# A change to a kernel

A Trainium2 kernel in Tile. Each change is traced through the code before it is run; then its result is given, and at the end why.

## The inputs

From the reference program:

~~~python
D_MODEL = 1024
BATCH = 1
SEQ = 2048
DEPTH = 2
DEC_BATCH = 8
DEC_SEQ = 16
PAST_LEN = 1024
CHUNK = 64
N_MIXERS = 2
N_S5 = (DEPTH + 1) // 2
N_GDN = DEPTH // 2
EPS = 1e-6
S5_WIDTH = D_MODEL
S5_GROUP = 16
S5_GROUPS = S5_WIDTH // S5_GROUP
S5_STATE = 64
GDN_DK = 128
GDN_DV = 128
GDN_QK_HEADS = D_MODEL // 256
GDN_V_HEADS = 2 * GDN_QK_HEADS
GDN_QK_WIDTH = GDN_QK_HEADS * GDN_DK
GDN_V_WIDTH = GDN_V_HEADS * GDN_DV
GDN_CONV = 4
GDN_CONV_CH = 2 * GDN_QK_WIDTH + GDN_V_WIDTH
GDN_IN = GDN_CONV_CH + GDN_V_WIDTH + 2 * GDN_V_HEADS
kernel_name = "s5_gdn_hybrid_stream_step"
F32 = jnp.float32
_drawn_inputs = setup_inputs
def setup_inputs(seed: int = 0) -> dict:
    key = jax.random.key(seed)
    ks = iter(jax.random.split(key, 40))
    def nrm(shape, s):
        return jax.random.normal(next(ks), shape, F32) * s
    def unif(shape, lo, hi):
        return jax.random.uniform(next(ks), shape, F32, minval=lo, maxval=hi)
    D, E, G, P = D_MODEL, S5_WIDTH, S5_GROUPS, S5_STATE
    lam_im = jnp.broadcast_to(jnp.pi * jnp.arange(P, dtype=F32), (N_S5, G, P))
    dt = jnp.exp(unif((N_GDN, GDN_V_HEADS), math.log(1e-3), math.log(1e-1)))
    return {
        "x_prompt": nrm((BATCH, SEQ, D), 1.0),
        "x_sample": nrm((DEC_BATCH, DEC_SEQ, D), 1.0),
        "c_prompt": nrm((BATCH, D), 1.0),
        "c_sample": nrm((DEC_BATCH, D), 1.0),
        "state_s5_re": nrm((N_S5, DEC_BATCH, G, P), 0.1),
        "state_s5_im": nrm((N_S5, DEC_BATCH, G, P), 0.1),
        "state_gdn": nrm((N_GDN, DEC_BATCH, GDN_V_HEADS, GDN_DK, GDN_DV), 0.1),
        "state_gdn_conv": nrm((N_GDN, DEC_BATCH, GDN_CONV - 1, GDN_CONV_CH), 1.0),
        "norm_g": 1.0 + nrm((DEPTH, D), 0.02),
        "w_ada": nrm((DEPTH, D, 3 * D), 0.5 * D ** -0.5),
        "b_ada": nrm((DEPTH, 3 * D), 0.02),
        "s5_w_in": nrm((N_S5, D, 2 * E), D ** -0.5),
        "s5_log_step": unif((N_S5, G), math.log(1e-3), math.log(1e-1)),
        "s5_lambda_re": -0.5 + nrm((N_S5, G, P), 0.01),
        "s5_lambda_im": lam_im + nrm((N_S5, G, P), 0.01),
        "s5_b_re": nrm((N_S5, G, P, S5_GROUP), (2 * S5_GROUP) ** -0.5),
        "s5_b_im": nrm((N_S5, G, P, S5_GROUP), (2 * S5_GROUP) ** -0.5),
        "s5_c_re": nrm((N_S5, G, S5_GROUP, P), 0.5),
        "s5_c_im": nrm((N_S5, G, S5_GROUP, P), 0.5),
        "s5_d": nrm((N_S5, E), 1.0),
        "s5_w_glu": nrm((N_S5, E, E), E ** -0.5),
        "s5_b_glu": nrm((N_S5, E), 0.02),
        "s5_w_out": nrm((N_S5, E, D), E ** -0.5),
        "gdn_w_in": nrm((N_GDN, D, GDN_IN), D ** -0.5),
        "gdn_conv_w": nrm((N_GDN, GDN_CONV, GDN_CONV_CH), 0.5),
        "gdn_a_log": jnp.log(unif((N_GDN, GDN_V_HEADS), 1.0, 16.0)),
        "gdn_dt_bias": dt + jnp.log(-jnp.expm1(-dt)),
        "gdn_norm_g": 1.0 + nrm((N_GDN, GDN_DV), 0.02),
        "gdn_w_out": nrm((N_GDN, GDN_V_WIDTH, D), GDN_V_WIDTH ** -0.5),
        "final_g": 1.0 + nrm((D,), 0.02),
    }
def setup_inputs(seed=0):
    import zlib
    import numpy as np
    out = dict(_drawn_inputs(seed))
    spreads = {}
    factors = {'s5_lambda_re': 10.687, 's5_b_glu': 57.365, 'gdn_norm_g': 28.315, 'final_g': 8.354}
    for name, (base, spread) in spreads.items():
        noise = np.random.default_rng([zlib.crc32(name.encode()), seed]).standard_normal(out[name].shape)
        drawn = base * np.exp(spread * noise) if base else spread * noise
        out[name] = __import__('jax').numpy.asarray(drawn.astype(out[name].dtype))
    for name, factor in factors.items():
        out[name] = (out[name] * factor).astype(out[name].dtype)
    return out
~~~

## The kernel

This version passes the check below. Parts that the changes do not touch are left out, as marked.

~~~python
import math
from contextlib import ExitStack
import numpy as np
import concourse.bass as bass
import concourse.tile as tile
from concourse import mybir
from concourse._compat import with_exitstack
from concourse.masks import make_identity
F32 = mybir.dt.float32
F32R = mybir.dt.float32r
I32 = mybir.dt.int32
AF = mybir.ActivationFunctionType
ALU = mybir.AluOpType
PSUM = bass.MemoryType.PSUM
DRAM = bass.MemoryType.DRAM
P = 128
# ... lines 17 to 34 left out
def bc(ap, axis, n):
    a = ap.unsqueeze(axis)
    shape = list(a.shape)
    shape[axis] = n
    return a.broadcast_to(shape)
# ... lines 40 to 42 left out
def kernel_body(ctx: ExitStack, tc: tile.TileContext, I, O, upto="Z"):
# ... lines 44 to 57 left out
    T, V, S, G, SY = (Engine(e) for e in (nc.tensor, nc.vector, nc.scalar, nc.gpsimd, nc.sync))
# ... lines 59 to 108 left out
    def load_w(hi, lo, src, raw, after=(), E=V):
# ... lines 110 to 136 left out
        V.tensor_scalar(p, r, cf[8], cf[7], op0=ALU.mult, op1=ALU.add)
# ... lines 138 to 141 left out
        V.tensor_scalar(ki, ki, 127, None, op0=ALU.add)
        V.tensor_scalar(ki, ki, 23, None, op0=ALU.logical_shift_left)
        V.scalar_tensor_tensor(out, p, 1.0, ki.bitcast(F32), op0=ALU.add, op1=ALU.mult)
    def ada_steps(gi, pool, pps, mpool, mtag):
        c0, acc = gi * 2048, []
        def step(k):
# ... lines 148 to 156 left out
            for j in range(4):
                T.matmul(ps[32 * j:32 * j + 32, :], lhsT=cs[:, k, :], rhs=wt[j],
                         start=(k == 0), stop=(k == KC - 1), tile_position=(0, 32 * j))
# ... lines 160 to 171 left out
        return [lambda k=k: step(k) for k in range(KC)] + [finish]
# ... lines 173 to 192 left out
    with ExitStack() as pa:
        xp = pa.enter_context(tc.tile_pool(reuse_waits="tile", name="xp", bufs=3))
        sst = pa.enter_context(tc.tile_pool(reuse_waits="tile", name="sst", bufs=1))
# ... lines 196 to 215 left out
        def norm_r(acc, r=None, fold=False):
            ps = psn.tile([P, NCH], F32, tag="ms", name="ms")
            if fold:
                V.tensor_add(acc[:, 0], acc[:, 0], acc[:, 1])
            for hf in range(1 if fold else 2):
                T.matmul(ps, lhsT=onesd, rhs=acc[:, hf], start=(hf == 0), stop=(fold or hf == 1))
# ... lines 222 to 228 left out
        def norm_x(xt, fold=False):
            return norm_mul(xt, norm_r(norm_sq(xt), fold=fold))
# ... lines 231 to 255 left out
        fold = sst.tile([P, 9], F32, name="fold")
        V.tensor_add(fold, ident[:, 0:9], ident[:, 32:41])
        V.tensor_add(fold, fold, ident[:, 64:73])
        V.tensor_add(fold, fold, ident[:, 96:105])
# ... lines 260 to 286 left out
        def first_mod(k, wt):
            for kc in range(KC):
                j = kc % 4
                T.matmul(psm[32 * j:32 * j + 32, 0:256], lhsT=cs[:, kc, :], rhs=wt[kc // 4][:, j].rearrange("p w n -> p (w n)"),
                         start=(kc < 4), stop=(kc >= 4), tile_position=(0, 32 * j))
# ... lines 292 to 294 left out
        def first_scale(k, mA):
            psc = psn.tile([P, 2, 16], F32, tag="ms", name=f"psc{k}")
            for w in range(2):
                T.matmul(psc[:, w, 0:9], lhsT=mA[:, w * P:w * P + P], rhs=fold, start=True, stop=True)
# ... lines 299 to 317 left out
        for hf in range(2):
            SY.dma_start(xcur[:, 4 * hf:4 * hf + 4], I["xT"][512 * hf:512 * hf + 512, 0:NCH].rearrange("(k p) n -> p k n", p=P))
        wt, raws = load_mod(0), [load_raw(0), load_raw(1)]
        T.ordered = V.ordered = S.ordered = True
# ... lines 322 to 364 left out
        after = [V.last]
        T.ordered = V.ordered = S.ordered = False
# ... lines 367 to 377 left out
        for j, (q0, add) in enumerate(((0.25, math.pi / 2), (0.0, 0.0))):
# ... lines 379 to 436 left out
        def s5_tables(part):
            prs = slice(part * 4, part * 4 + 4)
            sp = sst.tile([P, 2, SPW], F32, tag="sp", name=f"sp{part}")
            pw = sp[:, :, PWO:BBO].rearrange("p b (l r n) -> p r b l n", l=2, r=3)
            pi, pr = pw[:, 0], pw[:, 1]
            pt1 = sst.tile([P, 2, 2, 4], F32, tag="pt1", name="pt1")
            pt2 = sst.tile([P, 2, 2, 4], F32, tag="pt2", name="pt2")
            G.memset(pr[:, :, :, 0], 1.0)
            G.memset(pi[:, :, :, 0], 0.0)
            for h, d in ((0, pr), (1, pi)):
                G.tensor_copy(d[:, :, :, 1], abar[:, h, prs].rearrange("p (b l) -> p b l", b=2))
            n = 1
            while n < 8:
                cmul(pr[:, :, :, n + 1:2 * n + 1], pi[:, :, :, n + 1:2 * n + 1],
                     pr[:, :, :, 1:n + 1], pi[:, :, :, 1:n + 1],
                     pr[:, :, :, n:n + 1].broadcast_to([P, 2, 2, n]),
                     pi[:, :, :, n:n + 1].broadcast_to([P, 2, 2, n]),
                     pt1[:, :, :, 0:n], pt2[:, :, :, 0:n], E=G)
                n *= 2
            G.tensor_scalar(pw[:, 2], pi, -1.0, None, op0=ALU.mult)
            E = nc.gpsimd if part else SY
            bb = sst.tile([P, 2, 4, 16], F32, tag="bb", name=f"bb{part}")
            for i in range(2):
                E.dma_start(bb[:, i], I["bN"][:, i, prs])
                E.dma_start(sp[:, :, CCO + 32 * i:CCO + 32 * i + 32], I["cN"][:, i, prs].rearrange("p (b l) c -> p b (l c)", b=2))
            tb = sst.tile([P, 4, 16], F32, tag="tb", name="tb")
            tb2 = sst.tile([P, 4, 16], F32, tag="tb2", name="tb2")
            ov = sp[:, :, BBO:BDO].rearrange("p b (r l c) -> p r b l c", r=2, l=2)
            for r, (x, y, op) in enumerate(((0, 1, ALU.subtract), (1, 0, ALU.add))):
                G.tensor_mul(tb, bb[:, x], bc(nr[:, prs], 2, 16))
                G.tensor_mul(tb2, bb[:, y], bc(ni[:, prs], 2, 16))
                G.tensor_tensor(ov[:, r], tb.rearrange("p (b l) c -> p b l c", b=2),
                                tb2.rearrange("p (b l) c -> p b l c", b=2), op=op)
            G.memset(sp[:, :, BDO:CCO], 0.0)
            bv = sp[:, :, BBO:BDO].rearrange("p b (q c) -> p b q c", c=16)
            dv = sp[:, :, BDO:CCO].rearrange("p b (q g c) -> p b q g c", g=2, c=16)
            for g2 in range(2):
                ln = slice(64 * g2, 64 * g2 + 64)
                G.tensor_copy(dv[ln, :, :, g2], bv[ln])
            for i in range(2):
                nc.gpsimd.dma_start(sp_d[2 * part + i], sp[:, i])
        def rot_table(part):
            prs = slice(2 * part, 2 * part + 2)
            tw = rtp.tile([P, 2, 2, SEG], F32, tag="tw", name=f"tw{part}")
            q1 = rtp.tile([P, 2, 64], F32, tag="q1", name="q1")
            q2 = rtp.tile([P, 2, 64], F32, tag="q2", name="q2")
            V.tensor_copy(tw[:, :, :, 0], gk[:, :, 0, prs].rearrange("p r g -> p g r"))
            for lv in range(7):
                n = 1 << lv
                cmul(tw[:, :, 0, n:2 * n], tw[:, :, 1, n:2 * n], tw[:, :, 0, 0:n], tw[:, :, 1, 0:n],
                     bc(gk[:, 0, lv, prs], 2, n), bc(gk[:, 1, lv, prs], 2, n),
                     q1[:, :, 0:n], q2[:, :, 0:n], E=V)
            nc.scalar.dma_start(tw_d[part], tw)
        ada = ada_steps(1, wr, psa, sp1, "sq") + ada_steps(2, wr, psa, sp1, "sq")
        for j in range(8):
            hh, hl = hcur
            T.ordered = j == 1
            for cb in range(8):
                if cb == 4:
                    if j < 7:
                        hcur = apply_mod(j + 1, xnext) if j else hnext
                    V.ordered = S.ordered = j == 0
                    if j < 6:
                        xn, xl = load_x(j + 2)
                        if j == 0:
                            xnext = norm_x(xn)
                    V.ordered = S.ordered = False
                    s5_tables(j)
                    SY.ordered = False
                    with later(after):
                        for i in range(3 * j, min(3 * j + 3, 16)):
                            rot_table(i)
                if j > 0:
                    ps = psd4.tile([P, NCH], F32, tag="d", name=f"pd{j}_{cb}")
# ... lines 511 to 517 stand in the diff
        wz_hi, wz_lo = pairs(wp, "wz")
        for cb in range(8):
            with tc.issue_after(xl):
                load_w(wz_hi[cb], wz_lo[cb], col_block(I["w_in0"], 8 + cb),
                       wr.tile([P, KC, P], F32, tag="r", name=f"wr1_{cb}"))
    if upto == "A":
        return dict(u_d=u_d, h0_d=h0_d, sp_d=sp_d, tw_d=tw_d)
    zst = {"n": 0}
    hp = pab.enter_context(tc.tile_pool(reuse_waits="tile", name="hpz", bufs=3))
    def load_h0(j):
        hh, hl = [], []
        for hf in range(2):
            xt = xz.tile([P, 4, NCH], F32, tag="x", name=f"hz{j}_{hf}")
            nc.sync.dma_start(xt, h0_d[j][512 * hf:512 * hf + 512].rearrange("(k p) n -> p k n", p=P))
            a, b = split_x(f"z{j}", xt, hf)
            hh, hl = hh + a, hl + b
        return hh, hl
    def z_block():
        j, cb = divmod(zst["n"], 8)
        zst["n"] += 1
        if cb == 0:
            zst["cur"] = zst.pop("next")
        if cb == 2 and j < 7:
            zst["next"] = load_h0(j + 1)
        hh, hl = zst["cur"]
        ps = psd.tile([P, NCH], F32, tag="d", name=f"pdz{j}_{cb}")
        mm3(ps, ks(wz_hi[cb]), ks(wz_lo[cb]), hh, hl)
        o = ev.tile([P, NCH], F32, tag="o", name=f"evz{j}_{cb}")
        S.copy(o, ps)
        nc.scalar.dma_start(z_d[j][cb], o)
    with ExitStack() as pb:
        ps5 = pb.enter_context(ExitStack())
        b2 = ps5.enter_context(tc.tile_pool(reuse_waits="tile", name="b2", bufs=2))
        b1 = ps5.enter_context(tc.tile_pool(reuse_waits="tile", name="b1", bufs=1))
        b3 = ps5.enter_context(tc.tile_pool(reuse_waits="tile", name="b3", bufs=3))
        ps_t = pb.enter_context(tc.tile_pool(reuse_waits="tile", name="ps_t", bufs=1, space=PSUM))
        ps_b = pb.enter_context(tc.tile_pool(reuse_waits="tile", name="ps_b", bufs=1, space=PSUM))
        ps_y = pb.enter_context(tc.tile_pool(reuse_waits="tile", name="ps_y", bufs=2, space=PSUM))
        stN = b1.tile([P, 32, 2, 8], F32, name="stN")
        nc.sync.dma_start(stN, I["stN"])
        ax = b1.tile([P, 32, 2, 8], F32, name="ax")
        ar_, ai_ = bc(a8[:, 0], 2, 8), bc(a8[:, 1], 2, 8)
        def advance(dst, src):
            axt = b1.tile([P, 32, 8], F32, tag="abtt", name="axt")
            G.tensor_mul(dst[:, :, 0], src[:, :, 0], ar_)
            G.tensor_mul(axt, src[:, :, 1], ai_)
            G.tensor_sub(dst[:, :, 0], dst[:, :, 0], axt)
            G.tensor_mul(dst[:, :, 1], src[:, :, 0], ai_)
            G.tensor_mul(axt, src[:, :, 1], ar_)
            G.tensor_add(dst[:, :, 1], dst[:, :, 1], axt)
        advance(ax, stN)
        fsp = b1.tile([P, 32, 2], F32, name="fsp")
        bs = b1.tile([P, 32, 2, 8, 2], F32, name="bs")
        fe = b1.tile([P, 2, 32, 2], F32, name="fe")
        def s5_setup(b):
            sp = b3.tile([P, SPW], F32, tag="sp", bufs=2, name=f"sp_{b}")
            nc.sync.dma_start(sp, sp_d[b])
            pw = sp[:, PWO:BBO].rearrange("p (l r n) -> p l r n", l=2, r=3)
            bbv = sp[:, BBO:BDO].rearrange("p (r l c) -> p r l c", r=2, l=2)
            bdv = sp[:, BDO:CCO].rearrange("p (r l m) -> p r l m", r=2, l=2)
            ccv = sp[:, CCO:SPW].rearrange("p (r l c) -> p r l c", r=2, l=2)
            abt = b1.tile([P, 2, 2, 8, 16], F32, tag="abt", name=f"abt{b}")
            tt = b1.tile([P, 2, 2, 9, 16], F32, tag="tt", name=f"abtt{b}")
            for l in range(2):
                V.tensor_mul(abt[:, l], bc(bc(bbv[:, 0, l], 1, 8), 1, 2), bc(pw[:, l, 0:2, 0:8], 3, 16))
                V.tensor_mul(tt[:, l, :, 0:8], bc(bc(bbv[:, 1, l], 1, 8), 1, 2), bc(pw[:, l, 1:3, 0:8], 3, 16))
            V.tensor_add(abt.rearrange("p l r n c -> p (l r) (n c)"), abt.rearrange("p l r n c -> p (l r) (n c)"),
                         tt.rearrange("p l r n c -> p (l r) (n c)")[:, :, 0:128])
            ab = b2.tile([P, 4, P], F32, tag="ab", name=f"ab{b}")
            pt = ps_t.tile([P, 4, P], F32, tag="t", name=f"abT{b}")
            for q in range(4):
                T.transpose(pt[:, q, :], abt[:, q // 2, q % 2].rearrange("p n c -> p (n c)"), ident)
            S.copy(ab, pt)
            ca = b3.tile([P, 2, 2, 9, 16], F32, tag="ca", bufs=2, name=f"ca{b}")
# ... lines 592 to 600 left out
            for l in range(2):
                for r in range(2):
                    T.matmul(pk[32 * l:32 * l + 32, :], lhsT=bdv[:, r, l],
                             rhs=ca[:, l, r, 0:8, :].rearrange("p n c -> p (n c)"), start=(r == 0), stop=(r == 1),
                             tile_position=(0, 32 * l))
# ... lines 606 to 621 left out
        def s5_main(b, u, tw, ca, ab, toe):
            prs = slice(2 * b, 2 * b + 2)
# ... lines 624 to 631 left out
            for pl in range(2):
                pb_ = ps_b.tile([P, 2, 512], F32, tag="b", name=f"pb{b}_{pl}")
                for ri in range(2):
                    for g2 in range(2):
                        T.matmul(pb_[64 * g2:64 * g2 + 64, ri, 0:NCH], lhsT=ab[:, 2 * pl + 1 - ri, 64 * g2:64 * g2 + 64],
                                 rhs=u[:, 2 * pl + g2], start=True, stop=True, tile_position=(0, 64 * g2))
# ... lines 638 to 669 left out
            for pl in range(2):
# ... lines 671 to 674 left out
                for r in range(2):
                    for wi, xi in ((0, 0), (0, 1), (1, 0)):
                        for i in range(2):
                            ln = slice(64 * i, 64 * i + 64)
                            i_ = T.matmul(pys[i], lhsT=ca[wi][ln, pl, r], rhs=xs[xi][ln, pl, r],
                                          start=False, stop=(r == 1 and wi == 1), tile_position=(64 * i, 0))
# ... lines 681 to 687 left out
        par = s5_setup(0)
        ld = s5_load(0)
        for b in range(16):
            nxt = (s5_load(b + 1), s5_setup(b + 1)) if b < 15 else None
            ends = s5_main(b, *ld, *par)
            if nxt:
                ld, par = nxt
# ... lines 695 to 715 left out
    with ExitStack() as px:
# ... lines 717 to 720 left out
        py = px.enter_context(ExitStack())
# ... lines 722 to 727 left out
        def rpool(es, nm, bufs):
            return es.enter_context(tc.tile_pool(reuse_waits="tile", name=nm, bufs=bufs, side="right"))
# ... lines 730 to 735 left out
        CG = (slice(0, 128), slice(128, 224), slice(224, NCH))
# ... lines 737 to 741 left out
        def split_h(h, s0, sn, src, E):
            for g in range(3):
                hv, lv = (slots(t, g)[:, s0:s0 + sn] for t in h)
                S.copy(hv, src[:, :, CG[g]])
                E.tensor_sub(lv, src[:, :, CG[g]], hv.bitcast(F32))
        def load_h(k, E=V):
            rows = slice(k * P, (k + 1) * P)
            parts = []
            if k in (1, 4):
                for s0, sn in ((2, 2), (4, 2), (6, 2), (1, 1)) if k == 1 else ((2, 3), (5, 3), (1, 1)):
                    if sn < 3:
                        xk = d3.tile([P, 2, NCH], F32, tag="ac", name=f"xk{k}_{s0}")[:, 0:sn]
                    else:
                        xk = wst.tile([P, 3, NCH], F32, tag="wh" if s0 == 2 else "wl", name=f"xk{k}_{s0}")
                    nc.sync.dma_start(xk, h_d[1][rows] if s0 == 1 else h_d[0][rows, s0 - 2:s0 - 2 + sn])
                    parts.append((s0, sn, xk))
            else:
# ... lines 759 to 762 left out
                nc.sync.dma_start(xk[:, 1:7], h_d[0][rows])
                nc.sync.dma_start(xk[:, 0:1], h_d[1][rows])
                parts.append((1, 7, xk))
            def split(h):
                for s0, sn, src in parts:
                    split_h(h, s0, sn, src, E)
            return split
        def c_load(j, after=()):
# ... lines 771 to 802 left out
        for j in range(8):
# ... lines 804 to 828 left out
            else:
                py.close()
                pc.close()
                cst2 = ctx.enter_context(tc.tile_pool(reuse_waits="tile", name="cst2", bufs=1, side="right"))
                sc = {n: cst2.tile([P, 17, 8], F32, name="sc_" + n) for n in ("cb", "nc2", "ku", "beta", "egl", "eg")}
                egls = cst2.tile([P, 8, 8], F32, name="egls")
# ... lines 835 to 888 left out
            for ob in range(8):
# ... lines 890 to 892 left out
                if ob % 4 == 3:
                    o4 = slice(ob - 3, ob + 1)
# ... lines 895 to 902 left out
    def epool(nm, bufs, **kw):
        return pe.enter_context(tc.tile_pool(reuse_waits="tile", name=nm, bufs=bufs, **kw))
    def epar(n):
        return eb if n % 2 else ea0
    def epx(n):
        return eb1 if n % 2 else ea0
    def h4(ap, hf):
        return ap[:, 4 * hf:4 * hf + 4]
    def load_x(n, t, loads_only=False):
        smp = t == 16
        kq = (eb1 if n == 1 else ea0).tile([P, 8, P], F32, tag="kq", name=f"ekq{t}")
        SY.dma_start(kq, kq_d[t])
        ra = None if smp else (eb1 if n % 2 else e1).tile([P, 8, P], F32, tag="ra", name=f"era{t}")
# ... lines 916 to 955 left out
    def k_turn(p, E=G):
        n, t, kq, kh = (p[i] for i in ("n", "t", "kq", "kh"))
        p["kup"] = kup = epar(n).tile([P, 8, P], F32, tag="kup", name=f"kup{t}")
        pk = pse.tile([P, 4, P], F32, tag="e", name=f"epk{t}")
        for h in range(4):
            T.transpose(pk[:, h, :], kq[:, h, :], ident)
        V.tensor_mul(kup.rearrange("p (h r) i -> p h r i", r=2), bc(pk, 2, 2),
                     bc(sc["ku"][:, t].rearrange("p (h r) -> p h r", r=2), 3, P))
        if kh is not None:
            p["kl"] = kl = eb1.tile([P, 8, P], F32R, tag="kq", name=f"ekl{t}")
            E.tensor_sub(kl, kq, kh.bitcast(F32))
    def k_prod(p):
        t, kq, kh, ra, rb = (p[i] for i in ("t", "kq", "kh", "ra", "rb"))
        pg = [pse.tile([P, 2, 2, P], F32, tag="e", name=f"epg{t}_{hf}") for hf in range(2)]
        for w in range(4):
            s = slice(w, w + 5, 4)
            mmk(pg[w // 2][:, w % 2], p, w, *((kq[:, s], None) if kh is None else (p["kl"][:, s], kh[:, s])))
        for w_, r_ in ((0, ra), (1, rb)):
            for hf in range(2) if r_ is not None else ():
                rv = h4(r_, hf).rearrange("p (h r) i -> p h r i", r=2)
# ... lines 976 to 979 left out
    def v_turn(p):
        n, t, vt = p["n"], p["t"], p["vt"]
        p["bv"] = bv = epar(n).tile([P, 8, P], F32, tag="bv", name=f"bv{t}")
        for hf in range(2):
            pv = pse.tile([P, 4, P], F32, tag="e", name=f"epv{t}_{hf}")
            for h in range(4):
                T.transpose(pv[:, h, :], vt[:, 4 * hf + h, :], ident)
            V.tensor_mul(h4(bv, hf), pv, bc(sc["beta"][:, t, 4 * hf:4 * hf + 4], 2, P))
            yield
    def invert(p):
        t, ra, x, y = (p[i] for i in ("t", "ra", "x", "y"))
        pq = pse.tile([P, 8, 32], F32, tag="e", name=f"epq{t}")
        for h in range(8):
            for b in (0, 2):
                r0, r1 = slice(32 * b, 32 * b + 32), slice(32 * b + 32, 32 * b + 64)
                T.matmul(pq[r1, h, :], lhsT=ra[r0, h, r1], rhs=y[r0, h, 0:32], start=True, stop=True,
                         tile_position=(32 * b, 32 * b + 32))
        qt = eb1.tile([P, 8, 32], F32, tag="qt", name=f"qt{t}")
# ... lines 998 to 1000 left out
        px_ = pse.tile([P, 8, 32], F32, tag="e", name=f"epx{t}")
        for h in range(8):
            for b in (0, 2):
                r0, r1 = slice(32 * b, 32 * b + 32), slice(32 * b + 32, 32 * b + 64)
                T.matmul(px_[r0, h, :], lhsT=qt[r1, h, :], rhs=x[r1, h, r1], start=True, stop=True,
                         tile_position=(32 * b + 32, 32 * b))
            T.matmul(px_[32:64, h, :], lhsT=x[32:64, h, 32:64], rhs=qt[32:64, h, :], start=True, stop=True,
                     tile_position=(32, 32))
# ... lines 1009 to 1012 left out
        halves = (slice(0, 64), slice(64, 128))
        pq = pse.tile([P, 4, 64], F32, tag="e", name=f"epq2{t}")
        for h in range(8):
            T.matmul(pq[halves[h % 2], h // 2, :], lhsT=ra[0:64, h, 64:128], rhs=y[0:64, h, :], start=True, stop=True,
                     tile_position=(0, 64 * (h % 2)))
        qt2 = eb1.tile([P, 8, 64], F32, tag="qt", name=f"qt2{t}")
        S.copy(qt2[64:128, 0::2], pq[0:64])
        V.tensor_copy(qt2[64:128, 1::2], pq[64:128])
        yield
        px_ = pse.tile([P, 4, 64], F32, tag="e", name=f"epx2{t}")
        for h in range(8):
            T.matmul(px_[halves[h % 2], h // 2, :], lhsT=qt2[64:128, h, :], rhs=x[64:128, h, 64:128],
                     start=True, stop=True, tile_position=(64, 64 * (h % 2)))
        S.mul(x[0:64, 0::2, 64:128], px_[0:64], -1.0)
        V.tensor_scalar(x[0:64, 1::2, 64:128], px_[64:128], -1.0, None, op0=ALU.mult)
        yield
    def ohl(w_, i, dt, nm):
        return ((eb if w_ else eb1) if i % 2 else ea1).tile([P, 8, P], dt, tag=("ohi", "olo")[w_], name=nm)
    def rsqrt(out, ss, n, w, nm):
        ms = es.tile([P, 8], F32, tag="nms", name=f"nms{nm}")[:, 0:w]
        tt = es.tile([P, 8], F32, tag="ntt", name=f"ntt{nm}")[:, 0:w]
        S.activation(tt, ss, AF.Ln, scale=1.0 / n, bias=epst)
        S.activation(out, tt, AF.Exp, scale=-0.5)
        V.tensor_scalar(ms, ss, 1.0 / n, EPS, op0=ALU.mult, op1=ALU.add)
        V.tensor_mul(tt, out, out)
        V.tensor_mul(tt, tt, ms)
        V.tensor_scalar(tt, tt, -0.5, 1.5, op0=ALU.mult, op1=ALU.add)
        V.tensor_mul(out, out, tt)
    def load_z(t):
        zt = e1.tile([P, 8, P], F32, tag="zt", name=f"ezt{t}")
        SY.dma_start(zt, zz_d[t])
        return zt
    def gate(t, oo, ssq, zt=None):
        zt = zt or load_z(t)
        rs = es.tile([P, 8], F32, tag="rs", name=f"rs{t}")
        rsqrt(rs, ssq, P, 8, f"h{t}")
        for hf in range(2):
            V.tensor_mul(h4(oo, hf), h4(oo, hf), bc(rs[:, 4 * hf:4 * hf + 4], 2, P))
        def split(between=lambda: None):
            hi = ohl(0, t + 1, F32R, f"ohi{t}")
            lo = ohl(1, t + 1, F32R, f"olo{t}")
            obs = []
            for hf in range(2):
                pT = psh.tile([P, 4, P], F32, tag="h", name=f"poT{t}_{hf}")
                for i in range(4):
                    T.transpose(pT[:, i], oo[:, 4 * hf + i], ident)
                ob = e2.tile([P, 4, P], F32, tag="ob", name=f"ob{t}_{hf}")
                V.scalar_tensor_tensor(ob, pT, ngd, h4(zt, hf), op0=ALU.mult, op1=ALU.mult)
                obs.append(ob)
            between()
            for hf, ob in enumerate(obs):
                S.copy(h4(hi, hf), ob)
                (V if t > 14 else G).tensor_sub(h4(lo, hf), ob, h4(hi, hf).bitcast(F32))
            return hi, lo
        return split
    def sample(p, between):
        n, t, kq, kup, bv, x, pt_ = (p[i] for i in ("n", "t", "kq", "kup", "bv", "x", "rb"))
        ssq = es.tile([P, 8], F32, tag="ssq", name=f"ssq{t}")
        oo = epar(n).tile([P, 8, P], F32, tag="vo", name=f"oo{t}")
        nck = es.tile([P, 2, 8], F32, name="nck")
        egk = es.tile([P, 2, 8], F32, name="egk")
        V.tensor_mul(nck, bc(sc["nc2"][:, t], 1, 2), bc(par, 2, 8))
        V.tensor_mul(egk, bc(sc["eg"][:, t], 1, 2), bc(par, 2, 8))
        def first(h):
            pool, tg = ((wsr, "wr"), (eb1, "ohi"), (ea1, "ohi"), (ea1, "olo"))[h % 4]
            s0 = pool.tile([P, 8, P], F32, tag=tg, name=f"s0_{h}")
            SY.dma_start(s0, I["S0"][:, h].rearrange("q k v -> k q v"))
            p1 = pse.tile([P, 2, 2, P], F32, tag="e", name=f"sp1{h}")
            for w_ in range(2):
                for a in range(4):
                    T.matmul(p1[32 * a:32 * a + 32, w_], lhsT=kq[:, h // 2 + 4 * w_, 32 * a:32 * a + 32],
                             rhs=s0[:, 2 * a:2 * a + 2, :], start=True, stop=True, tile_position=(0, 32 * a))
            r = es.tile([P, P], F32, tag="sqe", name=f"sr{h}")
            V.scalar_tensor_tensor(r, p1[:, 0, 0], nck[:, 0, h:h + 1], bv[:, h], op0=ALU.mult, op1=ALU.add)
            V.scalar_tensor_tensor(r, p1[:, 0, 1], nck[:, 1, h:h + 1], r, op0=ALU.mult, op1=ALU.add)
            S.activation(oo[:, h], p1[:, 1, 0], AF.Copy, scale=egk[:, 0, h:h + 1])
            V.scalar_tensor_tensor(oo[:, h], p1[:, 1, 1], egk[:, 1, h:h + 1], oo[:, h], op0=ALU.mult, op1=ALU.add)
            return s0, r
        def second(h, s0, r):
            p2 = psh.tile([P, 2, P], F32, tag="h", name=f"sp2{h}")
            T.matmul(p2[:, 0], lhsT=x[:, h, :], rhs=r, start=True, stop=True)
            vn = es.tile([P, P], F32, tag="sr", name=f"svn{h}")
            S.copy(vn, p2[:, 0])
# ... lines 1096 to 1110 stand in the diff
            nxa = first(h + 1) if h < 7 else None
            second(h, *a)
            a = nxa
            between(h)
        return lambda zt: gate(t, oo, ssq, zt)
    def below(m, val, strict, blk):
        G.affine_select(out=m, in_=m, compare_op=ALU.is_gt if strict else ALU.is_ge, fill=val, base=0,
                        pattern=[[1, P]], channel_multiplier=-1)
        if blk:
            m3 = m.rearrange("p (a b) -> p a b", b=16)
            G.affine_select(out=m3, in_=m3, compare_op=ALU.is_ge, fill=val, base=0,
                            pattern=[[-16, 8], [0, 16]], channel_multiplier=1)
    G.memset(maskB, 0.0)
    below(maskB, NEG, False, False)
    G.memset(maskBs, 0.0)
    below(maskBs, NEG, False, True)
    G.memset(maskA, 0.0)
    below(maskA, NEG, True, False)
    with pd:
        hpb = rpool(pd, "hpb", 1)
        ph1 = pd.enter_context(ExitStack())
        hpb1 = rpool(ph1, "hpb1", 1)
        hh_ += h_tiles((hpb1, hpb, hpb), range(3, KC), (0, 2, 1))
        def hcols(n0, n, s0=0):
            g = sum(8 * q.stop <= n0 for q in CG)
            c = slice(n0 // 8 - CG[g].start, (n0 + n) // 8 - CG[g].start)
            return [[slots(h[i], g)[:, s0:, c] for h in hh_] for i in range(2)]
        def by_token(ps, n):
            return ps.rearrange("p (s c) -> p c s", c=n // 8)
        psmp.__exit__(None, None, None)
        pd1 = pd.enter_context(ExitStack())
        psd1 = pd1.enter_context(tc.tile_pool(reuse_waits="tile", name="psd1", bufs=5, space=PSUM))
        pss = pd1.enter_context(tc.tile_pool(reuse_waits="tile", name="pss", bufs=3, space=PSUM))
        first = [psd1.tile([P, 512], F32, tag="d", name=f"pc0_{n0}") for n0, n in NATT]
        def first_block(k):
            for i in (0, 3, 4, 1, 2):
                n0, n = NATT[i]
                h, l = (t[k] for t in hcols(n0, n, 1))
                ps = first[i][:, 0:7 * n // 8]
                T.matmul(ps, lhsT=wnext[0][:, k], rhs=h, start=(k == 0), stop=False)
                T.matmul(ps, lhsT=wnext[0][:, k], rhs=l, start=False, stop=False)
                T.matmul(ps, lhsT=wnext[1][:, k], rhs=h, start=False, stop=(k == KC - 1))
        lds = [load_h(3), load_h(4), load_h(5), load_h(6)]
        T.ordered = True
        first_block(0)
        norm(pss.tile([P, 512], F32, tag="s", name="msc")[:, 0:NCH])
        first_block(1)
        first_block(2)
        for k in range(3, KC):
            lds[k - 3](hh_[k])
            if k == 3:
                lds.append(load_h(7))
            first_block(k)
        V.tensor_mul(xs, xs, bc(r[:, NPC:NCH].rearrange("p (q h) -> p q h", h=2), 1, 8))
        V.tensor_mul(xs, xs, bc(gs1[:, :, 1:9], 3, 2))
        V.tensor_add(xs, xs, bc(dsh, 3, 2))
        h0 = [xa_pool.tile([P, KC, NCH], F32R, tag=t, name=t + "_0") for t in ("gh", "gl")]
        first0 = pss.tile([P, 512], F32, tag="s", name="pc0_s")[:, 0:NCH]
        for k in range(KC):
            sh, xi = modT[:, 24 + k, 0:1], xa[:, k]
            V.scalar_tensor_tensor(xi[:, 0:NPC], r[:, 0:NPC], gs1[:, k, 0:1], xi[:, 0:NPC], op0=ALU.mult, op1=ALU.mult)
            S.activation(h0[0][:, k], xi, AF.Identity, bias=sh)
            V.scalar_tensor_tensor(h0[1][:, k], xi, sh, h0[0][:, k].bitcast(F32), op0=ALU.add, op1=ALU.subtract)
        mm3(first0, ks(wnext[0]), ks(wnext[1]), ks(h0[0]), ks(h0[1]))
        T.ordered = False
        for g in range(3):
            for k in range(KC):
                hv, lv = (slots(t, g)[:, 0] for t in hh_[k])
                S.copy(hv, h0[0][:, k, CG[g]].bitcast(F32))
                G.tensor_copy(lv, h0[1][:, k, CG[g]].bitcast(F32))
        xap.__exit__(None, None, None)
        d1 = rpool(pd1, "d1", 1)
        convw = d1.tile([P, 16, 4], F32, name="convw")
        nc.sync.dma_start(convw, I["convw"])
# ... lines 1185 to 1195 left out
        def conv_block(b, w, hooks={}):
# ... lines 1197 to 1246 left out
            def sums(after):
                pr = pss.tile([P, 512], F32, tag="s", name=f"pr{b}")
                pl = pss.tile([P, 4], F32, tag="s", name=f"prl{b}")
                with tc.issue_after(after):
                    for tt in range(4):
                        T.matmul(pr[32 * tt:32 * tt + 32, :], lhsT=one1, rhs=sqf[:, tt * 512:(tt + 1) * 512],
                                 start=True, stop=True, tile_position=(0, 32 * tt))
# ... lines 1254 to 1264 left out
        with ExitStack() as pq:
            sqp = pq.enter_context(tc.tile_pool(reuse_waits="tile", name="sqp", bufs=1, side="right"))
            xq = pq.enter_context(tc.tile_pool(reuse_waits="tile", name="xq", bufs=1, side="right"))
            def x1_order(k, hf):
                cs_ = slice(136 * hf, 136 * hf + 136)
                xk = xq.tile([P, 8, 136], F32, tag="xk", bufs=2, name=f"x1k{k}_{hf}")
                nc.sync.dma_start(xk, x1_d[k * P:(k + 1) * P, :, cs_])
                def turn(i):
                    xn = xq.tile([P, 272], F32, tag="xn", bufs=3, name=f"x1n{k}_{hf}_{i}")
                    S.copy(xn.rearrange("p (c s) -> p s c", s=8), xk[:, :, 34 * i:34 * i + 34])
                    c0 = 1088 * hf + 272 * i
                    nc.scalar.dma_start(x1n_d[k * P:(k + 1) * P, c0:c0 + 272], xn)
# ... lines 1277 to 1323 left out
        with ExitStack() as pq:
# ... lines 1325 to 1334 left out
            G.affine_select(out=blv, in_=blv, compare_op=ALU.is_ge, fill=0.0, base=0,
                            pattern=[[-16, 8], [0, 16]], channel_multiplier=1)
            G.affine_select(out=blv, in_=blv, compare_op=ALU.is_ge, fill=0.0, base=15,
                            pattern=[[16, 8], [0, 16]], channel_multiplier=-1)
# ... lines 1339 to 1397 left out
            rows = arr("rows", 2)
            V.tensor_add(rows[:, 0], gcum, lnb)
            V.tensor_add(rows[:, 0], rows[:, 0], lk)
            V.tensor_add(rows[:, 1], gcum, lq)
            ex, eo = a4, b4
            V.tensor_copy(ex[:, 0], lnb)
            V.tensor_copy(ex[:, 1], rows[:, 0])
# ... lines 1405 to 1412 left out
            dexp([t_[:, 0:136] for t_ in tmp], sc["eg"].rearrange("p t h -> p (t h)"),
                 rows[:, 1].rearrange("p t h -> p (t h)"))
            dexp([t_[:, 0:64] for t_ in tmp], egls.rearrange("p a b -> p (a b)"),
                 gc[:, 2].rearrange("p t h -> p (t h)")[:, 0:64])
            for w_ in range(2):
                rf = rows[:, w_].rearrange("p t h -> p (t h)")
# ... lines 1419 to 1440 left out
        for b in range(4):
            rs, cs_ = slice(32 * b, 32 * b + 32), slice(32 * b, 32 * b + 32)
            G.tensor_copy(m32[rs, 0], maskA[rs, cs_])
            G.tensor_copy(m32[rs, 1], mAs[rs, cs_])
        def diag_blocks(qd, ts):
# ... lines 1446 to 1461 left out
            def products(i, t, after):
                kt = kts[i]
                with tc.issue_after(after):
                    for h in range(4):
                        for b in range(4):
                            T.matmul(pt[32 * b:32 * b + 32, i, h, :], lhsT=kt[:, h, 32 * b:32 * b + 32],
                                     rhs=kt[:, h, 32 * b:32 * b + 32], start=True, stop=True,
                                     tile_position=(0, 32 * b))
            return ra, rf, pt, {i + 1: [lambda after, i=i, t=t: products(i, t, after)] for i, t in enumerate(ts)}
        def lane_solve(qd, ts, ra, rf, pt):
            n = len(ts)
            ln = 32 * n
            rv = rf.rearrange("p (h r) i -> p h r i", r=2)
            V.tensor_mul(rv, rv, bc(pt[:, 0:n].rearrange("p t h i -> p (t h) i"), 2, 2))
            for i in range(n):
                nc.scalar.dma_start(dram_ap(nd_d[qd][i], 0, [[32, P], [4096, 8], [1, 32]]), ra[:, i])
            nn = lp.tile([P, 32, 32], F32, tag="nn", name=f"nn{qd}")
            xx = lp.tile([P, 32, 32], F32, tag="xx", name=f"xx{qd}")
            tp = lp.tile([P, 256], F32, tag="tp", name=f"tp{qd}")
            nc.sync.dma_start(nn[0:ln].rearrange("p a b -> p (a b)"), nd_d[qd].rearrange("t l n -> (t l) n"))
            G.memset(xx, 0.0)
            G.memset(xx.rearrange("p a b -> p (a b)")[:, 0:1024:33], 1.0)
            for k in range(31, 0, -1):
                m = 32 - k
                tv = tp[0:ln, 0:k * m].rearrange("p (a b) -> p a b", a=k)
                V.tensor_mul(tv, bc(nn[0:ln, 0:k, k], 2, m), bc(xx[0:ln, k, k:32], 1, k))
                V.tensor_sub(xx[0:ln, 0:k, k:32], xx[0:ln, 0:k, k:32], tv)
            nc.sync.dma_start(xd_d[qd].rearrange("t l n -> (t l) n"), xx[0:ln].rearrange("p a b -> p (a b)"))
            if qd == 4:
                return
            S.copy(nn[0:ln], xx[0:ln].rearrange("p a b -> p b a"))
            nc.sync.dma_start(yd_d[qd].rearrange("t l n -> (t l) n"), nn[0:ln].rearrange("p a b -> p (a b)"))
        solve = {9: 0, 10: 4, 11: 1, 13: 2, 15: 3}
        for b in range(9, 16):
            w = wnext
            wnext = load_blk((b + 1) * P)
            if b not in solve:
                conv_block(b, w)
                continue
            qd = solve[b]
            ts = range(4 * qd, min(4 * qd + 4, 17))
            *dg, hooks = diag_blocks(qd, ts)
            conv_block(b, w, hooks)
            lane_solve(qd, ts, *dg)
        pl_.close()
        nc.sync.dma_start(O["ho"], hout)
        for b in range(16, 21):
            w = wnext
            wnext = load_blk((b + 1) * P)
            for n0, n in NATT:
                gate_cols(b, w, n0, n, psd1, "d")
        pd1.close()
        ea0 = epool("ea0", 1)
        pso, psh, pse = (epool(nm, n, space=PSUM) for nm, n in (("pso", 2), ("psh", 4), ("pse", 2)))
        xf = [ea0.tile([P, 8, P], F32, name="xf0")]
        G.memset(xf[0], 0.0)
        for hf in range(2):
            pt = psh.tile([P, 512], F32, tag="h", name=f"pg9{hf}")
            for i in range(4):
                T.transpose(pt[0:9, i * P:(i + 1) * P], modT[:, 40 + 4 * hf + i, :], ident)
            g9 = d3.tile([P, 512], F32, tag="ac", name=f"g9{hf}")
            S.copy(g9[0:9], pt[0:9])
            nc.sync.dma_start(g1_d[:, 512 * hf:512 * hf + 512], g9[0:9])
        p16 = load_x(0, 16)
        k_prod(p16)
        k_turn(p16)
        load_v(p16)
        list(v_turn(p16))
        wz = {21: wnext}
        t_ = pbp.tile([P, 2, KC, P], F32R, tag="pb", name="wd23")
        wz[22] = load_blk(22 * P, dst=(t_[:, 0], t_[:, 1]))
        wz[23] = load_blk(23 * P)
        for b, w in wz.items():
            for n0, n in NATT[0:2]:
                gate_cols(b, w, n0, n, pso, "o")
        ph1.close()
        ea1, es, eb1 = epool("ea1", 1), epool("es", 2), epool("eb1", 1)
        ngd = es.tile([P, 1], F32, name="ngd")
# ... lines 1540 to 1550 stand in the diff
            G.memset(z_, 0.0)
        rest = [(b, w, n0, n) for n0, n in NATT[2:] for b, w in wz.items()]
        p0 = {}
        def between(h=8):
            with later([p0["ex"]] if p0 else []):
                i_ = gate_cols(*rest.pop(0), pso, "o")
            if h == 3:
                with later([i_]):
                    p0.update(load_x(1, 0))
                    k_prod(p0)
            if h == 5:
                list(invert(p0))
            return i_
        sample_gate = sample(p16, between)
        while rest:
            last_silu = between()
    if upto == "D":
        return dict(kq_d=kq_d, v_d=v_d, zz_d=zz_d, row_d=row_d, x1n_d=x1n_d, nd_d=nd_d, xd_d=xd_d, yd_d=yd_d)
    if True:
        eb, e1 = epool("eb", 1), epool("ee1", 1)
        ex, e2 = epool("eex", 2), epool("ee2", 2)
        with tc.issue_after(last_silu):
            S.preload_act_table_set("natural_log_exp_and_others")
        w2_raw, w2_hi, w2_lo = [], [None] * KC, []
        w2_hi[0:4] = [e1.tile([P, D], F32R, name=f"w2h{k}") for k in range(4)]
        w2_raw.append(e1.tile([P, D], F32R, tag="w2r0", name="w2l0"))
        w2_raw += [e1.tile([P, D], F32, tag=f"w2r{k + 1}" if k < KC - 1 else "x1", name=f"w2r{k}") for k in range(KC)]
        w2_hi[4:8] = [e1.tile([P, D], F32R, name=f"w2h{k}") for k in range(4, KC)]
        state = {}
        def ks_prod(p):
            t, bv = p["t"], p["bv"]
            sh, sl = state["S"]
            for hf in range(2):
                p1 = psh.tile([P, 4, P], F32, tag="h", name=f"pks{t}_{hf}")
                for i in range(2):
                    s = 2 * hf + i
                    mmk(p1[:, 2 * i:2 * i + 2], p, s, sl[:, 2 * s:2 * s + 2, :], sh[:, 2 * s:2 * s + 2, :])
                for i in range(4):
                    h = 4 * hf + i
                    V.scalar_tensor_tensor(bv[:, h], p1[:, i], sc["nc2"][:, t, h:h + 1], bv[:, h],
                                           op0=ALU.mult, op1=ALU.add)
        def qs_prod(p):
            t, oo = p["t"], p["oo"]
            sh, sl = state["S"]
            for hf in range(2):
                pq = psh.tile([P, 4, P], F32, tag="h", name=f"pqs{t}_{hf}")
                for i in range(2):
                    s = 2 * hf + i
                    mmk(pq[:, 2 * i:2 * i + 2], p, 4 + s, sl[:, 2 * s:2 * s + 2, :], sh[:, 2 * s:2 * s + 2, :])
                for i in range(4):
                    h = 4 * hf + i
                    S.activation(oo[:, h], pq[:, i], AF.Copy, scale=sc["eg"][:, t, h:h + 1])
                yield
        def new_values(p):
            t, x, bv = p["t"], p["x"], p["bv"]
            p["vn"] = []
            for hf in range(2):
                p2 = psh.tile([P, 4, P], F32, tag="h", name=f"pvn{t}_{hf}")
                for i in range(4):
                    T.matmul(p2[:, i], lhsT=x[:, 4 * hf + i, :], rhs=bv[:, 4 * hf + i], start=True, stop=True)
                vn = e2.tile([P, 4, P], F32, tag="vn", name=f"vn{t}_{hf}")
                S.copy(vn, p2)
                p["vn"].append(vn)
        def new_state(p):
            t, kup = p["t"], p["kup"]
            nh = ea1.tile([P, 8, P], F32R, tag="S", name=f"Sh{t}")
            nl = eb1.tile([P, 8, P], F32R, tag="S", name=f"Sl{t}")
            for hf in range(2):
                p3 = psh.tile([P, 4, P], F32, tag="h", name=f"psu{t}_{hf}")
                for i in range(4):
                    T.matmul(p3[:, i], lhsT=kup[:, 4 * hf + i, :], rhs=p["vn"][hf][:, i], start=True, stop=True)
                if t == 0:
                    V.tensor_copy(h4(Sf, hf), p3)
                else:
# ... lines 1625 to 1628 left out
                if t < 15:
                    S.copy(h4(nh, hf), h4(Sf, hf))
                    G.tensor_sub(h4(nl, hf), h4(Sf, hf), h4(nh, hf).bitcast(F32))
            state["S"] = nh, nl
        def outputs(p):
            t, oo = p["t"], p["oo"]
            ssq = es.tile([P, 8], F32, tag="ssq", name=f"ssq{t}")
            for hf in range(2):
                p4 = psh.tile([P, 4, P], F32, tag="h", name=f"poc{t}_{hf}")
                for i in range(4):
                    T.matmul(p4[:, i], lhsT=p["rb"][:, 4 * hf + i, :], rhs=p["vn"][hf][:, i], start=True, stop=True)
                if t == 0:
                    V.tensor_copy(h4(oo, hf), p4)
                else:
                    V.tensor_add(h4(oo, hf), h4(oo, hf), p4)
                for i in range(4):
                    S.activation(p4[:, i], oo[:, 4 * hf + i], AF.Square,
                                 accum_out=ssq[:, 4 * hf + i:4 * hf + i + 1])
            return t, oo, ssq
        def project(t, hi, lo):
# ... lines 1649 to 1656 left out
            cols = [slice(hf * 512, hf * 512 + 512) for hf in range(2)]
# ... lines 1658 to 1663 left out
            def residual(hf, ps):
                xh = xo[:, cols[hf]]
                V.tensor_mul(xh, ps, gr[:, cols[hf]])
                px = psh.tile([P, 512], F32, tag="h", name=f"epx1{t}_{hf}")
# ... lines 1668 to 1706 left out
        V.ordered = True
# ... lines 1708 to 1829 left out
    I = {k: nc.dram_tensor("in_" + k, v.shape, F32, kind="ExternalInput").ap() for k, v in arrays.items()}
# ... lines 1831 to 1837 left out
    nc, _ = _build(arrays)
    r = run_bass_kernel_spmd(nc, [{"in_" + k: v for k, v in arrays.items()}], core_ids=[0])
    return _unlay({k: r.results[0]["out_" + k] for k in _OSHAPE})
~~~

## The check

Each version is built for the chip and then run in the instruction-level simulator with its race detector on. The run must end, and the outputs must be finite and agree with the reference within bounds. A version can fail by a data race, a semaphore race, a deadlock, NaN or inf, wrong values, a read of memory that it has not written, or a refusal by the build. The simulator fills memory that was never written with NaN and refuses most reads of bytes that still belong to an earlier tile. Tile gives a tile its slot at its first write; tiles of one tag take their slots in the order in which the code first writes them, while other ready work may be reordered; a deadlock over slots is found when the kernel is built.

## Change 1, to the kernel above

~~~diff
--- before.py
+++ after.py
@@ -511,7 +511,7 @@
                     i_ = mm3(ps, ks(wu_hi[cb]), ks(wu_lo[cb]), hh, hl)
                     store_u(j, cb, ps)
                 if cb == 7 and 0 < j < 6:
-                    xnext = norm_x(xn)
+                    xnext = norm_x(xn, fold=True)
                 if j > 1 and cb % 3 == 1:
                     with later([xl, i_]):
                         ada.pop(0)()
@@ -1096,15 +1096,16 @@
             T.matmul(p2[:, 1], lhsT=pt_[:, h, :], rhs=vn, start=True, stop=True)
             V.tensor_add(oo[:, h], oo[:, h], p2[:, 1])
             S.activation(p2[:, 1], oo[:, h], AF.Square, accum_out=ssq[:, h:h + 1])
-            vm = (eb1 if h % 2 else ea1).tile([P, 8, P], F32, tag="S", name=f"vm{h}")
-            V.tensor_mul(vm, bc(vn, 1, 8), bc(seq, 2, P))
-            for hf in range(2):
-                p4 = psh.tile([P, 4, P], F32, tag="h", name=f"sp4{h}_{hf}")
-                T.matmul(p4, lhsT=kup[:, h], rhs=h4(vm, hf), start=True, stop=True)
-                for qq in range(4):
-                    q = 4 * hf + qq
-                    V.scalar_tensor_tensor(s0[:, q], s0[:, q], egls[:, q, h:h + 1], p4[:, qq],
-                                           op0=ALU.mult, op1=ALU.add)
+            vm = (eb1 if h % 2 else ea1).tile([P, 2, P], F32, tag="S", name=f"vm{h}")
+            V.tensor_mul(vm, bc(vn, 1, 2), bc(par, 2, P))
+            p4 = [psh.tile([P, 4, P], F32, tag="h", name=f"sp4{h}_{hf}") for hf in range(2)]
+            for a in (0, 2, 1, 3):
+                rows = slice(32 * a, 32 * a + 32)
+                T.matmul(p4[a // 2][:, 2 * (a % 2):2 * (a % 2) + 2], lhsT=kup[rows, h], rhs=vm[rows], start=True, stop=True,
+                         tile_position=(32 * a, 0))
+            for q in (0, 1, 4, 5, 2, 3, 6, 7):
+                V.scalar_tensor_tensor(s0[:, q], s0[:, q], egls[:, q, h:h + 1], p4[q // 4][:, q % 4],
+                                       op0=ALU.mult, op1=ALU.add)
             nc.gpsimd.dma_start(O["gdns"][:, h].rearrange("q k v -> k q v"), s0)
         a = first(0)
         for h in range(8):
@@ -1540,11 +1541,6 @@
         nc.sync.dma_start(ngd, I["ngd"])
         par = es.tile([P, 2], F32, name="par")
         V.tensor_reduce(par, ident.rearrange("p (a q b) -> p q a b", q=2, b=16), axis=mybir.AxisListType.XY, op=ALU.add)
-        seq = es.tile([P, 8], F32, name="seq")
-        G.memset(seq, 1.0)
-        for base, step, m in ((0, -16, 1), (15, 16, -1)):
-            G.affine_select(out=seq, in_=seq, compare_op=ALU.is_ge, fill=0.0, base=base,
-                            pattern=[[step, 8]], channel_multiplier=m)
         xf.append(eb1.tile([P, 8, P], F32, name="xf1"))
         y64 = {1: eb1.tile([P, 8, 64], F32, name="y641")}
         for z_ in (xf[1], y64[1]):
~~~

### Trace

1. The hunks, in order.
- Hunk 1: `norm_x(xn)` at `cb == 7` gains `fold=True`. It touches `acc`, the PSUM tile `ps` of tag "ms" in `psn`, and `onesd`.
- Hunk 2: in `second(h)`, `vm` (tag "S", `eb1`/`ea1`) shrinks from [P, 8, P] to [P, 2, P] and is masked by `par` in place of `seq`. Two full matmuls become four K=32 row-tile matmuls into two live `psh` tiles `p4[0]`, `p4[1]` (tag "h"). The `s0` update runs in the order q = 0, 1, 4, 5, 2, 3, 6, 7.
- Hunk 3: `seq`, its memset and its two `affine_select` calls on GpSimd are removed.

2. Hunk 1, values. With fold, `V.tensor_add(acc[:, 0], acc[:, 0], acc[:, 1])` runs, then one matmul with `start=(hf == 0)` true and `stop=(fold or hf == 1)` true. `onesd.T @ (acc0 + acc1)` equals the sum of the two accumulated products up to fp32 rounding. Both add inputs are SBUF views of one tile and start at the same partition. `norm_sq` and the rest of `norm_r` are left out; the printed lines give the same `ps`.

3. Hunk 2, the mask. `ident.rearrange("p (a q b) -> p q a b", q=2, b=16)` reduced over XY gives `par[p, q] = 1` when (p // 16) % 2 == q. The removed `seq` kept p − 16s ≥ 0 and 15 + 16s − p ≥ 0, so `seq[p, s] = 1` for p // 16 == s. Old result: `p4` for sequence s = Σ over p in 16s..16s+15 of `kup[p, h, :]ᵀ vn[p, :]`. New result for row tile a, slot w: Σ over p in 32a..32a+31 with parity w, that is p in 32a+16w..32a+16w+15, sequence 2a + w.
- a = 0: `p4[0][:, 0:2]`, sequences 0, 1.
- a = 2: `p4[1][:, 0:2]`, sequences 4, 5.
- a = 1: `p4[0][:, 2:4]`, sequences 2, 3.
- a = 3: `p4[1][:, 2:4]`, sequences 6, 7.

The reader takes `p4[q // 4][:, q % 4]`: q = 2 reads `p4[0][:, 2]`, q = 5 reads `p4[1][:, 1]`, q = 7 reads `p4[1][:, 3]`. Each is the right sequence, and all eight slots are written. The arithmetic agrees with the old code.

4. Who writes the new inputs first? `par` is written by `V.tensor_reduce` before `sample(p16, between)` is called, and `nck`, `egk` read it there too. `vn` is written by `S.copy(vn, p2[:, 0])`. `vm` is written whole: `bc(vn, 1, 2)` is [P, 2, P], `bc(par, 2, P)` is [P, 2, P], both SBUF from partition 0. `kup` is written whole in `k_turn(p16)`. No unwritten byte is read.

5. Operand legality. `lhsT=kup[rows, h]` is [32, 128] and `rhs=vm[rows]` is [32, 2, 128]; both start at partition 32a, which matches the row of `tile_position=(32 * a, 0)`. The output starts at PSUM partition 0, with 128 partitions and 256 fp32 columns, under 512. The Trainium skill, "TensorE: Matmul & The Clock Gate", allows row positions 0, 32, 64, 96 when they equal the operands' start partitions. Each `scalar_tensor_tensor` has one PSUM tensor input, `p4[...]`, with `s0` and the pointer `egls[:, q, h:h + 1]` in SBUF at partition 0. These are legal operands.

6. Slots and space. `psh` has 4 bufs. In `second(h)`, `p2`, `p4[0]`, `p4[1]` are live together: 3 of 4 banks. First writes follow code order: `p2` (h), `p4[0]` at a = 0, `p4[1]` at a = 2, then `p2` (h + 1). For h = 0 three slots are taken and `p2` of h = 1 takes the fourth; `p4[0]` of h = 1 needs a slot back, and `p2` of h = 0 is freed by its add and Square, which depend on nothing later. The same holds at h = 4 and h = 7, so no cycle forms. `first` uses `pse` and `gate_cols` is handed `pso`. Tag "S" is still sized by `nh`/`nl` at [P, 8, P] where the pool is shared, so SBUF does not grow.

7. Written-bits. Every new matmul has `start=True, stop=True`. The a = 1 matmul clears the bits of the bank of `p4[0]` on all four quadrants, including columns 0..255 that a = 0 wrote. The Trainium skill, "PSUM — Partial Sum Buffer", says such a clear touches bits and not data, and no later matmul accumulates onto those columns. The values of a = 0 survive.

8. Banks against row tiles. A `p4` tile is 4 × 128 × 4 B = 2048 B per partition, exactly one bank. Call the bank of `p4[0]` X and that of `p4[1]` Y. The TensorE stream per head:
- row tile 0 → X, bytes 0..1023, partitions 0..127;
- row tile 64 → Y, bytes 0..1023;
- row tile 32 → X, bytes 1024..2047, partitions 0..127;
- row tile 96 → Y, bytes 1024..2047.

X is written by row tiles 0 and 32, Y by row tiles 64 and 96, in all four quadrants each. May these writes be in flight together? The Trainium skill, "PSUM — Partial Sum Buffer", states that different row tiles may not access one bank at the same time, that software must synchronise them, and that two such writes into one bank × quadrant raise the collision error; a different address in the bank does not help. Matmuls start and complete in program order, but that orders only starts and ends: matmuls on distinct row groups run concurrently, a few nanoseconds apart, while each streams 256 columns. The order (0, 2, 1, 3) puts one matmul between the two writers of a bank, and that matmul is on a third row group, so it overlaps both and fences nothing.

9. Is there a line that orders a = 1 after the completion of a = 0? The two write disjoint bytes and only read `kup` and `vm`, so no data dependency links them. The readers of `p4[0][:, 0:2]` are traced after all four matmuls, so no VectorE read stands between them. Tile gives two TensorE instructions on one bank queue order only; its bank tracking serialises pairs of different engines, and each row tile is meant to have a PSUM tile of its own. The last printed setting before `sample` is `T.ordered = False`; the `Engine` class is left out. All four matmuls become ready on the same event, the write of `vm`. In `invert`, by contrast, the row tiles b = 0 and b = 2 write `pq[r1, h, :]` on partitions 32..63 and 96..127, different quadrants. Here the quadrants coincide, and the pair (a = 0, a = 1) is an unordered bank conflict from h = 0, repeated for Y and for every head to h = 7.

10. The VectorE reads of X and Y against the matmuls are cross-engine pairs within a tile, which Tile serialises by bank. The store of `s0` depends on all eight updates.

11. Hunk 3. The removed GpSimd instructions ordered only `seq` and its reader `vm`; the memsets of `xf[1]` and `y64[1]` keep their own dependencies. No printed line still names `seq`.

12. Weighing. Values, shapes, slots and written-bits close in steps 2 to 7. The one fault is step 8 and 9: two row tiles write the same bank × quadrant with queue order alone between them, fixed by the code and independent of schedule. The operands are legal, so a refusal at build is less likely than a report by the race detector. The forecast is a failure by PSUM bank conflict in `second(0)`, at the matmul a = 1 into `p4[0]`.

Verdict before the run: it fails with a data race (chance of passing: 27 in 100).

### Result

The version failed with a data race.

~~~text
PsumBankConflict: PSUM bank conflict (core 0): PE WRITE(sp40_0_18912) and the earlier PE WRITE(sp40_0_18912) both use PSUM bank 3, partitions 0-31, and nothing orders them: the earlier instruction is PE instruction #10206 and engine PE is only synchronized with PE instructions through #10198. PSUM collision: two Tensor Engine matmuls from different row tiles (stationary operands at SBUF partitions 0 and 32, tiling mode 32x128) write the same PSUM bank quadrant (partitions 0-127 and 0-127) without ordering. The PE array runs different row tiles of one tiling mode concurrently; on trn2 this is NRT error 1004 (PSUM_COLLISION) at 4 or more fp32 columns per matmul and silently wrong sums at 1-2 columns.
Prior Instruction I-18914 :  PE Matmult wait:S[DVE_49]>=3141 out=[dt.float32@sp40_0_18912_set:[[512, 128], [1, 256]]] in=[dt.float32@vm0_18910_set:[[256, 32], [1, 256]], dt.float32@kup16_18646_set:[[1024, 32], [1, 128]]] start_tensor_calc=True stop_tensor_calc=True tile_size=(32, 128) tile_position=(0, 0) 
Current Instruction I-18916 :  PE Matmult out=[dt.float32@sp40_0_18912_set+256:[[512, 128], [1, 256]]] in=[dt.float32@vm0_18910_set+8192:[[256, 32], [1, 256]], dt.float32@kup16_18646_set+32768:[[1024, 32], [1, 128]]] start_tensor_calc=True stop_tensor_calc=True tile_size=(32, 128) tile_position=(32, 0)  update:S[PE_49]+=5
~~~

## Trying a fix

Steps 8 and 9 found this fault. The message names their pair in sp40_0: row tiles 0 and 32, PE instructions I-18914 and I-18916, both on bank 3, columns 0-255 and then 256-511. Each row tile needs its own PSUM tile.

~~~diff
--- before.py
+++ after.py
@@ -1099,11 +1099,11 @@
             vm = (eb1 if h % 2 else ea1).tile([P, 2, P], F32, tag="S", name=f"vm{h}")
             V.tensor_mul(vm, bc(vn, 1, 2), bc(par, 2, P))
-            p4 = [psh.tile([P, 4, P], F32, tag="h", name=f"sp4{h}_{hf}") for hf in range(2)]
-            for a in (0, 2, 1, 3):
+            p4 = [psh.tile([P, 2, P], F32, tag="h", name=f"sp4{h}_{a}") for a in range(4)]
+            for a in range(4):
                 rows = slice(32 * a, 32 * a + 32)
-                T.matmul(p4[a // 2][:, 2 * (a % 2):2 * (a % 2) + 2], lhsT=kup[rows, h], rhs=vm[rows], start=True, stop=True,
+                T.matmul(p4[a], lhsT=kup[rows, h], rhs=vm[rows], start=True, stop=True,
                          tile_position=(32 * a, 0))
-            for q in (0, 1, 4, 5, 2, 3, 6, 7):
-                V.scalar_tensor_tensor(s0[:, q], s0[:, q], egls[:, q, h:h + 1], p4[q // 4][:, q % 4],
+            for q in range(8):
+                V.scalar_tensor_tensor(s0[:, q], s0[:, q], egls[:, q, h:h + 1], p4[q // 2][:, q % 2],
                                        op0=ALU.mult, op1=ALU.add)
             nc.gpsimd.dma_start(O["gdns"][:, h].rearrange("q k v -> k q v"), s0)
~~~

Four live tiles occupy four banks, so no two row tiles share one; reuse by the next head waits for the VectorE reads. The new risk is slots: p2 and four p4 tiles make five against 4 bufs. The last p4 tile waits for the Square on p2, which depends on no p4, so no cycle forms. Sequence 2a + w is read from p4[a][:, w]. A second fault hidden later in the run remains possible. Chance of passing: 87 in 100.

The patched version passed the check.

The run confirms that four tiles of [P, 2, P] close the conflict, that the slots suffice and that the outputs agree in the simulator; the patched version was not run on a chip. The patch cures the fault and keeps the change, except for its issue order. It gives up slack: five tiles per head share 4 bufs. "Each row tile needs its own PSUM tile" is too strong: a wait on the earlier matmul's completion would also serve.

## Why change 1 failed

The deciding rule comes from the message and from the page cited in step 8: matmuls from different row tiles of one tiling mode may not write one bank × quadrant without synchronisation, even at different addresses. Before the change, each `p4` tile was written by one matmul over all 128 rows, so no second row tile wrote its bank. A chip would be harmed: at 256 fp32 columns per matmul, page and message both give error 1004.

The trace in hindsight. Steps 8 and 9 decided it, and both hold. Step 2 rested on the left-out `norm_sq`, and step 9 on the left-out `Engine` class; the message settles step 9, since it says that nothing orders the pair, and I-18916 is printed without a wait. The build accepted the operands and slots of steps 5 and 6. The patched version keeps `fold=True` and the `par` mask, which confirms the values of step 2 and the mask arithmetic of step 3 in the simulator. The slot table of step 3 is not confirmed, because the patched version indexes `p4` differently. The twin conflict on `p4[1]` (row tiles 64 and 96) is not in the message, and the patched version does not have it.

To carry over. When a 128-row matmul is split into row tiles with `tile_position=(32 * a, 0)`, list bank and output quadrants for each tile. Two row tiles of one tiling mode on one bank × quadrant need separate banks or quadrants, a wait on completion or an explicit drain; disjoint columns and an interleaved issue order do not separate them.
